# A change to a kernel

A Trainium2 kernel in Tile. Each change is traced through the code before it is run; then its result is given, and at the end why.

## The inputs

From the reference program:

~~~python
D_MODEL = 1024
BATCH = 1
SEQ = 1024
DEPTH = 2
DEC_BATCH = 1
DEC_SEQ = 64
PAST_LEN = 512
CHUNK = 64
N_EVEN = (DEPTH + 1) // 2
N_ODD = DEPTH // 2
EPS = 1e-6
ATTN_DIM = D_MODEL // 2
N_HEADS_A = 8
HEAD_DIM = ATTN_DIM // N_HEADS_A
N_KV_A = 2
GQA_REP = N_HEADS_A // N_KV_A
KV_DIM = N_KV_A * HEAD_DIM
N_IDX_HEADS = 8
IDX_DIM = 64
TOPK_MAX = 256
Q_BLOCK = 128
CONV_DIM = D_MODEL // 2
CONV_W = 3
SGU_DIM = D_MODEL
SGU_CHUNK = 128
N_SGU_GROUPS = 8
SGU_GROUP_CH = SGU_DIM // N_SGU_GROUPS
EVEN_SPLITS = (ATTN_DIM, KV_DIM, KV_DIM, ATTN_DIM, N_IDX_HEADS * IDX_DIM, IDX_DIM, N_IDX_HEADS,
               CONV_DIM, CONV_DIM, CONV_DIM, CONV_DIM)
EVEN_IN = sum(EVEN_SPLITS)
ODD_IN = 3 * SGU_DIM
kernel_name = "dsa_shortconv_sgu_streaming_step"
_drawn_inputs = setup_inputs
def setup_inputs(seed: int = 0) -> dict:
    key = jax.random.key(seed)
    k = jax.random.split(key, 21)
    def nrm(kk, shape, s):
        return jax.random.normal(kk, shape, jnp.float32) * s
    return {
        "x_prompt": nrm(k[0], (BATCH, SEQ, D_MODEL), 1.0),
        "x_sample": nrm(k[1], (DEC_BATCH, DEC_SEQ, D_MODEL), 1.0),
        "cache_a_k": nrm(k[2], (N_EVEN, DEC_BATCH, PAST_LEN, N_KV_A, HEAD_DIM), 1.0),
        "cache_a_v": nrm(k[3], (N_EVEN, DEC_BATCH, PAST_LEN, N_KV_A, HEAD_DIM), 1.0),
        "cache_a_kidx": nrm(k[4], (N_EVEN, DEC_BATCH, PAST_LEN, IDX_DIM), 1.0),
        "state_b_conv": nrm(k[5], (N_EVEN, DEC_BATCH, CONV_W - 1, CONV_DIM), 1.0),
        "c_prompt": nrm(k[6], (BATCH, D_MODEL), 1.0),
        "c_sample": nrm(k[7], (DEC_BATCH, D_MODEL), 1.0),
        "ada_w": nrm(k[8], (DEPTH, D_MODEL, 3 * D_MODEL), 0.5 * D_MODEL ** -0.5),
        "ada_b": nrm(k[9], (DEPTH, 3 * D_MODEL), 0.02),
        "norm_g": 1.0 + nrm(k[10], (DEPTH, D_MODEL), 0.02),
        "ev_w_in": nrm(k[11], (N_EVEN, D_MODEL, EVEN_IN), D_MODEL ** -0.5),
        "ev_conv_w": nrm(k[12], (N_EVEN, CONV_W, CONV_DIM), CONV_W ** -0.5),
        "ev_w_out": nrm(k[13], (N_EVEN, ATTN_DIM + CONV_DIM, D_MODEL), (ATTN_DIM + CONV_DIM) ** -0.5),
        "od_w_in": nrm(k[14], (N_ODD, D_MODEL, ODD_IN), D_MODEL ** -0.5),
        "od_ws": nrm(k[15], (N_ODD, N_SGU_GROUPS, SGU_CHUNK, SGU_CHUNK), 0.5 * SGU_CHUNK ** -0.5),
        "od_bs": 1.0 + nrm(k[16], (N_ODD, N_SGU_GROUPS, SGU_CHUNK), 0.1),
        "od_ln_g": 1.0 + nrm(k[17], (N_ODD, SGU_DIM), 0.02),
        "od_ln_b": nrm(k[18], (N_ODD, SGU_DIM), 0.02),
        "od_w_out": nrm(k[19], (N_ODD, SGU_DIM, D_MODEL), SGU_DIM ** -0.5),
        "final_g": 1.0 + nrm(k[20], (D_MODEL,), 0.02),
    }
def setup_inputs(seed=0):
    import zlib
    import numpy as np
    out = dict(_drawn_inputs(seed))
    spreads = {}
    factors = {'cache_a_k': 3.755,
     'cache_a_v': 2.982,
     'cache_a_kidx': 3.528,
     'state_b_conv': 2.891,
     'od_bs': 4.192,
     'od_ln_g': 2.877,
     'od_ln_b': 2.903,
     'final_g': 2.932}
    for name, (base, spread) in spreads.items():
        noise = np.random.default_rng([zlib.crc32(name.encode()), seed]).standard_normal(out[name].shape)
        drawn = base * np.exp(spread * noise) if base else spread * noise
        out[name] = __import__('jax').numpy.asarray(drawn.astype(out[name].dtype))
    for name, factor in factors.items():
        out[name] = (out[name] * factor).astype(out[name].dtype)
    return out
~~~

## The kernel

This version passes the check below. Parts that the changes do not touch are left out, as marked.

~~~python
from contextlib import ExitStack, contextmanager, nullcontext
from itertools import chain
import numpy as np
import concourse.bass as bass
import concourse.tile as tile
from concourse import mybir
F32 = mybir.dt.float32
F32R = mybir.dt.float32r
BF = mybir.dt.bfloat16
I32 = mybir.dt.int32
AF = mybir.ActivationFunctionType
OP = mybir.AluOpType
# ... lines 13 to 15 left out
KT = D // P
# ... lines 17 to 19 left out
TC = SEQ + 64
SO = SEQ
NBLK = SEQ // P
NS = PAST + DEC
# ... lines 24 to 31 left out
CW = 448
# ... lines 33 to 58 left out
COL = {j: n for n, j in enumerate(sum((g[0] for g in GROUPS), ()))}
# ... lines 60 to 66 left out
HW = 416
LAST_CHUNKS = ((0, HW), (HW, 2 * HW), (2 * HW, TC))
KH, Q = KT // 2, TC // 4
# ... lines 70 to 72 left out
class Trunk:
    def __init__(self, tc, ins, outs):
        self.tc, self.nc = tc, tc.nc
        self.i, self.o = ins, outs
# ... lines 77 to 79 left out
    def pool(self, name, side="left"):
        with self.tc.tile_pool(name=name, bufs=1, side=side, reuse_waits="tile") as p:
            yield p
# ... lines 83 to 87 left out
        return self.ps.tile([P, 512], F32, tag=tag, name=name, bufs={"pj": 2, "lg": 2, "pt": 2, "av": 1, "x": 1}[tag])
    def load(self, dst, src):
        self.lastload = self.nc.sync.dma_start(dst, src).ins
# ... lines 91 to 114 left out
    def ada_steps(self, l, u, raw, halt=False):
        nc = self.nc
        pt = self.bank("av", "ada_ps")
        for kt in range(KT):
            if kt:
                yield
# ... lines 121 to 125 left out
        if halt:
            yield
# ... lines 128 to 140 left out
    def ada_late(self, pool):
# ... lines 142 to 155 left out
        yield
        for i, (l, u) in enumerate(units):
            for k, _ in enumerate(self.ada_steps(l, u, lambda kt: halves[2 * i + kt // 4][:, kt % 4, :])):
                yield
# ... lines 160 to 162 left out
            yield
    def pace(self, after, n):
        with self.tc.issue_after(after):
# ... lines 166 to 170 left out
    def rstd_steps(self, name, w, *accs):
        nc = self.nc
        pt = self.bank("pt", name)
        n = len(pieces(w))
        for j, o in enumerate(pieces(w)):
            for i, acc in enumerate(accs):
# ... lines 177 to 181 left out
        yield
        for j, o in enumerate(pieces(w)):
            nc.tensor.transpose(pt[:, o:o + P], r[:, j:j + 1].to_broadcast([P, P]), self.ident)
        yield pt[:, 0:w]
    def weights(self, src, lo_eng="pool", pair=None, place=None):
# ... lines 187 to 190 left out
        self.load(raw, src)
        return self.weight_parts(raw, lo_eng, pair or (pool, n), place)
    def weight_parts(self, raw, lo_eng, pair, place=None):
# ... lines 194 to 199 left out
        nc.scalar.activation(hi, raw, AF.Copy)
        (nc.gpsimd if lo_eng == "pool" else nc.vector).tensor_sub(lo, raw, hi)
        return hi, lo
    def product(self, ps, w, c0, c1, kts=range(KT)):
        hi, lo = w
        mms = [(wt, at, kt) for kt in kts for wt, at in ((hi, self.ah), (hi, self.al), (lo, self.ah))]
        for n, (wt, at, kt) in enumerate(mms):
            last = self.nc.tensor.matmul(ps, wt[:, kt, :], at[:, kt, c0:c1], start=n == 0, stop=n == len(mms) - 1)
        return last.ins
    def steps(self, w, evac, chunks=range(NCH), n=2, tag=None):
        hi, lo = w
        k = 0
        for c in chunks:
# ... lines 213 to 216 left out
            for kt in range(KT):
                for i, (wt, at) in enumerate(((hi, self.ah), (hi, self.al), (lo, self.ah))):
                    if k and k % n == 0:
                        yield
                    k += 1
                    self.nc.tensor.matmul(ps, wt[:, kt, :], at[:, kt, a:b], start=kt == 0 and i == 0,
# ... lines 223 to 232 left out
    def split(self, hi, lo, src, lo_eng=None):
        self.lasthi = self.nc.scalar.activation(hi, src, AF.Copy).ins
        (lo_eng or self.nc.vector).tensor_sub(lo, src, hi)
    def startup(self, sp):
# ... lines 237 to 255 left out
        for kt in range(KT):
            sq = acc if kt == 0 else sp.tile([P, TC], F32, tag="hf0", name="sq0", bufs=2)
            for s in [slice(*c) for c in CHUNKS] if kt == KT - 1 else [slice(0, TC)]:
                nc.scalar.activation(sq[:, s], x[kt][:, s], AF.Square)
                if kt:
                    nc.vector.tensor_add(acc[:, s], acc[:, s], sq[:, s])
        nc.scalar.activation(self.cs[:, :, 0:2], self.ct, AF.Silu)
        def part(kt, ns=(0, 1), which=(0, 1, 2)):
            for i in which:
                wi, at = ((0, self.ah), (1, self.ah), (0, self.al))[i]
                for n in ns:
                    for c, (a, b) in enumerate(CHUNKS):
                        nc.tensor.matmul(first[n][c][:, 0:b - a], ws[n][wi][:, kt, :], at[:, kt, a:b],
# ... lines 269 to 272 left out
        def h(kts):
            hfs = []
            for kt in kts:
                hfs.append(sp.tile([P, TC], F32, tag="hf0", name="hf0", bufs=2))
                for out in (self.ah[:, kt, :], hfs[-1]):
                    for j, (a, b) in enumerate(((0, SEQ), (SEQ, TC))):
                        nc.scalar.activation(out[:, a:b], x[kt][:, a:b], AF.Identity, scale=self.modA[0][:, kt, j:j + 1],
                                             bias=self.mod[0][:, kt, j:j + 1])
            for kt, hf in zip(kts, hfs):
                if kt + 2 < KT:
                    scale(kt + 2)
                nc.vector.tensor_sub(self.al[:, kt, :], hf, self.ah[:, kt, :])
        with self.tc.manual_schedule(engines={mybir.EngineType.PE, mybir.EngineType.DVE, mybir.EngineType.Pool,
# ... lines 286 to 292 left out
            for c, tag in enumerate(("pj", "pj", "pt")):
                pt = self.bank(tag, "sums")
                a, b = CHUNKS[c]
                for j, o in enumerate(pieces(b - a)):
# ... lines 297 to 302 left out
            early = self.ada_steps(0, 0, lambda kt: raws[0][:, kt, :])
            for _ in range(4):
                next(early)
            for c, (a, b) in enumerate(CHUNKS):
                rb = self.bank("lg", "rstd0")
                for j, o in enumerate(pieces(b - a)):
                    nc.tensor.transpose(rb[:, o:o + P], rs[c][:, j:j + 1].to_broadcast([P, P]), self.ident)
                nc.scalar.activation(acc[:, a:b], rb[:, 0:b - a], AF.Copy)
            first = [[self.bank(t, "first") for t in ("pj", "pj", "lg")],
                     [self.bank(t, "first") for t in ("lg", "lg", "pt")]]
            ws = []
            for n, (pool, m) in enumerate(self.wslots):
                ws.append([pool.tile([P, KT, P], F32R, tag=f"w{p}{m}", name=f"w_{p}") for p in ("hi", "lo")])
            def w_split(n, a, b, eng):
                hi, lo = ws[n]
                nc.scalar.activation(hi[:, a:b, :], wraw[n][:, a:b, :], AF.Copy)
# ... lines 319 to 322 left out
            for _ in early:
# ... lines 324 to 347 left out
    def q_stack(self, pool, src, c0, w):
# ... lines 349 to 352 left out
        ev, od = src[0:64, :, c0:c0 + w], src[64:P, :, c0:c0 + w]
        nc.scalar.activation(s[0:64, :, 0, :], ev, AF.Copy)
        nc.gpsimd.tensor_sub(s[64:P, :, 0, :], ev, s[0:64, :, 0, :])
        nc.scalar.activation(s[64:P, :, 1, :], od, AF.Copy)
        nc.gpsimd.tensor_sub(s[0:64, :, 1, :], od, s[64:P, :, 1, :])
        return s
    def score_block(self, pool, n, lhs, nheads, kh, kl, wcol, out):
        nc = self.nc
        k, w = cut(n)
        for h in range(nheads):
            for c in range(k):
# ... lines 364 to 374 left out
                self.pace(mm.ins, 1)
    def scores(self, pool):
# ... lines 377 to 384 left out
        ps = self.bank("pt", "wis_ps")
# ... lines 386 to 391 left out
        nc.scalar.activation(kd[0][0:64, :], kiw[0:64, :], AF.Copy)
# ... lines 393 to 397 left out
        ks = [pool.tile([P, NS], F32R, name=f"ks{i}") for i in range(2)]
        self.split(ks[0][:, 0:PAST], ks[1][:, 0:PAST], raw)
        for i in range(2):
            nc.vector.tensor_copy(ks[i][:, PAST:NS], kd[i][:, SO:SO + DEC])
        for j, b in enumerate(SBLK):
# ... lines 403 to 408 left out
            else:
                st = self.q_stack(pool, self.qi, SO, DEC)
                self.score_block(pool, n, lambda h: st[:, h, :, :].rearrange("p e c -> p (e c)"), 4, ks[0], ks[1],
                                 lambda h: wis[:, h:h + 1], self.S[:, o:o + n])
                w = n // 2
                for c in range(2):
                    s = slice(o + c * w, o + (c + 1) * w)
                    other = pool.tile([P, 512], F32, tag="rel", name="other", bufs=3)
                    nc.scalar.activation(other[0:64, 0:w], self.S[64:P, s], AF.Copy)
                    nc.vector.tensor_add(self.S[0:64, s], self.S[0:64, s], other[0:64, 0:w])
                    nc.scalar.activation(self.S[64:P, s], self.S[0:64, s], AF.Copy)
    def topk(self, pool):
        nc = self.nc
        V = nc.vector
# ... lines 423 to 429 left out
        for j in range(NSB):
            n, k, p = SW[j], kk[j], slice(COL[j], COL[j] + 1)
            for i, x in enumerate((k - 1, n - k, 2 * k - n - 1, n + 1 - 2 * k)):
# ... lines 433 to 454 left out
        for j in sum((g[0] for g in GROUPS), ()):
            nc.scalar.activation(self.S[:, span(j)], self.S[:, span(j)], AF.Copy, scale=col(sgn, j))
# ... lines 457 to 462 left out
        V.tensor_tensor(flag, cv, limd, op=OP.is_le)
        exps = [2.0 ** e for e in (126, 64, 32, 16, 8, 4, 2, 1)]
        V.tensor_scalar(cand, tiny, exps[0], None, op0=OP.mult)
# ... lines 466 to 476 left out
        for i in range(len(exps) + steps):
            for n, p in enumerate(SPANS):
# ... lines 479 to 500 left out
        V.tensor_tensor(m, cv, limd, op=OP.is_le)
# ... lines 502 to 506 left out
    def masks(self, pool):
        nc = self.nc
        V, A = nc.vector, nc.scalar
# ... lines 510 to 513 left out
        def squares(n, bi, cum, p, sums):
            return A.activation(cum, bi, AF.Square, accum_out=sums[:, 1:2]).ins
        for j in range(NSB):
# ... lines 517 to 521 left out
            with self.tc.issue_after(square) if j else nullcontext():
# ... lines 523 to 526 left out
        for n, bi, cum, p, sums in rows:
# ... lines 528 to 530 left out
        for n, bi, *_ in rows:
            A.activation(bi, bi, AF.Copy, scale=MASK)
# ... lines 533 to 542 left out
    def logits(self, it, e, c):
# ... lines 544 to 557 left out
        pt = self.bank("lg", "logit_ps")
# ... lines 559 to 563 left out
        if c == k - 1:
            nc.scalar.activation(p, p, AF.Exp, scale=-1.0, bias=st[:, c:c + 1], accum_out=st[:, 2:3])
            nc.vector.reciprocal(st[:, 3:4], st[:, 2:3])
            self.lastnorm = nc.gpsimd.tensor_scalar(p, p, st[:, 3:4], 0.5, op0=OP.mult, op1=OP.mult).ins
    def transposes(self, pool, it, js):
        nc = self.nc
        n = self.keys_of(it)
        ps = [self.p[it, e][0] for e in range(1 if self.sample(it) else 2)]
        m = len(ps) * P
        pt = self.bank("pt", "p_ps")
# ... lines 574 to 576 left out
        for part in (full, [j for j in js if j not in full]):
# ... lines 578 to 580 left out
            for j in part:
                for i, p in enumerate(ps):
# ... lines 583 to 585 left out
            self.split(hi[0:r, x], lo[0:r, x], pt[0:r, x])
        return hi, lo
    def weighted(self, pool, it, js, parts):
# ... lines 589 to 595 left out
        for j in js:
            r = min(P, n - j * P)
            x = (j - js[0]) * m
            for i, part in enumerate(parts):
                self.lastav = nc.tensor.matmul(av[:, 0:m], self.vs[0:r, vbase + j, t // 2, :], part[0:r, x:x + m],
                                               start=j == 0 and i == 0, stop=(j + 1) * P >= n and i == 1).ins
        if (js[-1] + 1) * P >= n:
            low = self.cs.rearrange("p k c -> p (k c)")[0:64, :]
            nc.scalar.activation(low[:, 0:m], av[64:P, 0:m], AF.Copy)
# ... lines 605 to 607 left out
    def keys_values(self, pool, kt, vt):
        nc = self.nc
        for g in range(2):
            a, b = slice(64 * g, 64 * g + 64), slice(64 - 64 * g, P - 64 * g)
            self.split(self.kp[0][a, g, :], self.kp[1][a, g, :], kt[a, :], nc.gpsimd)
            for i in range(2):
                nc.scalar.activation(self.kp[i][b, g, :], self.kp[i][a, g, :], AF.Copy)
        for q in range(2):
# ... lines 616 to 620 left out
            for g in range(2):
                self.split(d[:, :, g, 0:64], d[:, :, g, 64:P], p4[:, :, g, :])
# ... lines 623 to 625 left out
        for g in range(2):
            self.split(d[:, :, g, 0:64], d[:, :, g, 64:P], r4[:, :, g, :], nc.gpsimd)
        pt = self.bank("pt", "vts_ps")
        nc.tensor.transpose(pt[0:DEC, 0:P], vt[:, SO:SO + DEC], self.ident)
        d = self.vs[0:DEC, 12, :, :]
        self.split(d[:, :, 0:64], d[:, :, 64:P], pt[0:DEC, 0:P].rearrange("p (g d) -> p g d", g=2))
    def exact_queries(self, dst, t, a, b, step):
        nc = self.nc
        for a in range(a, b, step):
            s = slice(a, a + step)
            for e in range(2):
                x, h, l = self.q[64 * e:64 * e + 64, t, s], slice(64 * e, 64 * e + 64), slice(64 - 64 * e, P - 64 * e)
                d = dst(e)
                nc.scalar.activation(d[h, s] if step > DEC else d[h], x, AF.Copy)
# ... lines 640 to 644 left out
    def sample_keys(self, pool):
        for g in range(2):
            raw = pool.tile([P, PAST], F32, tag="ptl", name="ckr", bufs=3)
            self.load(raw, self.i["ck"][g])
            self.split(self.kc[0][:, g, 0:PAST], self.kc[1][:, g, 0:PAST], raw, self.nc.gpsimd)
            for i in range(2):
                self.nc.scalar.activation(self.kc[i][:, g, PAST:NS], self.kp[i][:, g, SO:SO + DEC], AF.Copy)
# ... lines 652 to 667 left out
    def attend(self, pool, through, half):
        items = [(int(b[1]), "s") if isinstance(b, str) else (t, b) for t in range(4) for b in ORDER[t]]
        slots, first, pair = [], {}, []
        for i, it in enumerate(items):
# ... lines 672 to 680 left out
        waiting = []
        credit = 0.0
        for g in range(int(ahead[0][0]), len(slots) + LAG):
            if 0 <= g < len(slots):
# ... lines 685 to 687 left out
                if self.halved:
                    with self.tc.issue_after(self.lasthi), self.tc.issue_after(self.lastnorm):
# ... lines 690 to 710 left out
            if waiting and (len(waiting) > LAG or g >= len(slots)):
                it, js, parts = waiting.pop(0)
                self.weighted(pool, it, js, parts)
                if (js[-1] + 1) * P >= self.keys_of(it):
                    if it[1] == ORDER[it[0]][-1]:
                        through(it[0])
                    elif it == (3, ORDER[3][3]):
# ... lines 718 to 736 left out
    def layer0(self):
        nc = self.nc
        names = {(kind, t): n for n, (kind, t, _, _) in enumerate(even_tiles())}
# ... lines 740 to 742 left out
        def into(dst, f=AF.Copy):
# ... lines 744 to 746 left out
        def into_z(z):
            def evac(c, ps):
                a, b = CHUNKS[c]
                for d, e in ((a, min(b, SEQ)), (SEQ, b)):
                    if d < e:
                        o = 2 if d < SEQ else 4
                        nc.scalar.activation(z[:, o + d:o + e], ps[:, d - a:e - a], AF.Copy)
# ... lines 754 to 770 left out
        with ExitStack() as es:
# ... lines 772 to 783 left out
            with self.pool("index", "right") as ix:
# ... lines 785 to 798 left out
                def zs():
                    for c in range(NGZ):
                        fetch()
                        yield from self.steps(take(GZ, c), into(self.bo[:, c, :], AF.Silu), n=1, tag="pt")
                        yield
# ... lines 804 to 840 left out
            with self.pool("attn", "right") as ap:
# ... lines 842 to 865 left out
                def tiles():
                    while left:
                        kind, t = left[0]
                        while kind == GA and not (self.last if t == 3 else self.done >= t):
                            yield
# ... lines 871 to 873 left out
                        yield from self.steps(w, evacs[kind](t), n=1)
                        left.pop(0)
                        yield
# ... lines 877 to 904 left out
                with self.tc.manual_schedule(engines={mybir.EngineType.PE}):
                    self.queries(ap, 0)
                    for n in range(BEFORE):
                        if n == MASKS:
                            self.masks(ap)
                            with self.tc.issue_after(self.masked):
# ... lines 911 to 923 left out
    def spans(self, c):
        a, b = OUT_CHUNKS[c]
        m = min(max(SEQ - a, 0), b - a)
        return [(j, d, e) for j, (d, e) in enumerate(((0, m), (m, b - a))) if d < e]
    def out_split(self, c, k, eng=None):
        s = slice(*OUT_CHUNKS[c])
        self.split(self.ah[:, k, s], self.al[:, k, s], (self.q if k < 4 else self.bo)[:, k % 4, s], eng)
    def early_out(self, fetch):
        while not self.halved:
            yield
        while len(self.wo) < 2:
            fetch()
        ws = self.wo
        a, b = OUT_CHUNKS[0]
        self.early = [self.bank("pj", "op") for _ in range(2)]
        for n in range(KT + 2):
            if n < KT:
                self.out_split(0, OUT_KTS[n], self.nc.gpsimd if OUT_KTS[n] >= 4 else None)
            if n > 1:
                k = OUT_KTS[n - 2]
                for t in range(2):
                    for i, (wt, at) in enumerate(((0, self.ah), (0, self.al), (1, self.ah))):
                        self.nc.tensor.matmul(self.early[t][:, 0:b - a], ws[t][wt][:, k, :], at[:, k, a:b],
                                              start=n == 2 and i == 0, stop=n == KT + 1 and i == 2)
                        yield
    def out_projection(self, ws, after):
# ... lines 950 to 952 left out
        for c in range(NCH):
# ... lines 954 to 957 left out
            for t in range(KT):
                early = c == 0 and t < 2
                ps = self.early[t] if early else self.bank(tags[0], "op")
                tags = tags[1:] + tags[:1]
                if not early:
                    self.product(ps[:, 0:w], ws[t], a0, b0, OUT_KTS)
# ... lines 964 to 966 left out
                if t == 0:
                    nc.scalar.activation(acc, x[:, t, :], AF.Square)
                else:
                    sq = self.tmp.tile([P, CW], F32, tag="sq", name="sq", bufs=2)[:, 0:w]
                    self.lastsq = nc.scalar.activation(sq, x[:, t, :], AF.Square).ins
                    if t < KT - 1 or c < NCH - 1:
                        nc.gpsimd.tensor_add(acc, acc, sq)
                if c and t == 1:
                    after(c - 1, self.rstd("rstd", *accs[c - 1]))
            accs.append((w, acc) if c < NCH - 1 else (w, acc, sq))
            self.load(self.spill[:, :, a0:b0], x)
        return self.rstd_steps("rstd", *accs[-1])
    def h1(self, c, rb):
        nc = self.nc
        a0, b0 = OUT_CHUNKS[c]
        x, w = self.xc[c], b0 - a0
        for kt in range(KT):
            t = self.tmp.tile([P, CW], F32, tag="t1", name="t1", bufs=2)[:, 0:w]
            nc.vector.tensor_mul(t, x[:, kt, :], rb)
            for j, a, b in self.spans(c):
                sc, sh = self.modA[1][:, kt, j:j + 1], self.mod[1][:, kt, j:j + 1]
                nc.gpsimd.tensor_scalar(x[:, kt, a:b], t[:, a:b], sc, sh, op0=OP.mult, op1=OP.add)
                nc.scalar.activation(self.ah[:, kt, a0 + a:a0 + b], t[:, a:b], AF.Identity, scale=sc, bias=sh)
            nc.vector.tensor_sub(self.al[:, kt, a0:b0], x[:, kt, :], self.ah[:, kt, a0:b0])
    def final(self, c, rb):
        nc = self.nc
        x = self.xc[c]
        for kt in range(KT):
            nc.vector.scalar_tensor_tensor(x[:, kt, :], x[:, kt, :], self.fg[:, kt:kt + 1], rb,
                                           op0=OP.mult, op1=OP.mult)
            if kt % 2 and c == NCH - 1:
                self.load(self.o["y"][:, kt - 1:kt + 1, slice(*LAST_CHUNKS[c])], x[:, kt - 1:kt + 1, :])
        if c < NCH - 1:
            self.load(self.o["y"][:, :, slice(*LAST_CHUNKS[c])], x)
    def half_pieces(self):
        out = []
        for q in range(2):
            a, b = 2 * q * Q, (2 * q + 1) * Q
            cuts = {0, Q}
            for o, _ in OUT_CHUNKS:
                cuts |= {o - x for x in (a, b) if 0 < o - x < Q}
            cuts = sorted(cuts)
            def at(col):
                c = max(c for c in range(NCH) if OUT_CHUNKS[c][0] <= col)
                return c, col - OUT_CHUNKS[c][0]
            out += [(q * Q + d, e - d, at(a + d), at(b + d)) for d, e in zip(cuts, cuts[1:])]
        return sorted(out, key=lambda p: max(p[2][0], p[3][0]))
    def sums(self):
        V = self.nc.vector
        for _, n, (c1, o1), (c2, o2) in self.half_pieces():
            b11, b21 = (self.xc[c1][:, k:k + KH, o1:o1 + n] for k in (0, KH))
            b12, b22 = (self.xc[c2][:, k:k + KH, o2:o2 + n] for k in (0, KH))
            V.tensor_sub(b11, b12, b11)
            V.tensor_sub(b12, b22, b12)
            V.tensor_sub(b22, b22, b11)
            V.tensor_sub(b21, b21, b22)
    def sum_parts(self, ts):
        for o, n, (c1, o1), (c2, o2) in self.half_pieces():
            for t in ts:
                c, k, d = {1: (c1, 0, o1), 3: (c2, 0, o2), 2: (c2, KH, o2), 4: (c1, KH, o1)}[t]
                if t == 4:
                    e = o // Q * 2 * Q + Q + o % Q
                    hi, lo = (x[:, 0:KH, e:e + n] for x in (self.ah, self.al))
                else:
                    hi, lo = (x[:, :, o:o + n] for x in self.T[t])
                self.split(hi, lo, self.xc[c][:, k:k + KH, d:d + n])
    def quarter(self, name, q):
        if name[0] == "T" and name != "T4":
            return [x[:, :, q * Q:(q + 1) * Q] for x in self.T[int(name[1])]]
        k, o = {"B11": (0, 0), "B21": (KH, 0), "B22": (KH, Q), "T4": (0, Q)}[name]
        o += 2 * q * Q
        return [x[:, k:k + KH, o:o + Q] for x in (self.ah, self.al)]
    def pair_weights(self, s1, s2, early=False):
        nc = self.nc
        pool = self.wslots[0][0]
        (a11, a21), (a12, a22) = ([r[:, i] for i in range(2)] for r in (
            pool.tile([P, 2, KH, P], F32, tag=f"raw{n}", name="p_raw") for n in range(2)))
        for a, s in ((a11, s1[:, 0:KH]), (a21, s2[:, 0:KH]), (a22, s2[:, KH:KT]), (a12, s1[:, KH:KT])):
            self.load(a, s)
        def parts(src):
            self.turn += 1
            w = pool.tile([P, 2, KH, P], F32R, tag=("whi0", "wlo0", "whi1", "wlo1")[self.turn % 4], name="p_w")
            nc.scalar.activation(w[:, 0], src, AF.Copy)
            nc.gpsimd.tensor_sub(w[:, 1], src, w[:, 0])
            return w
        def total(n, f, x, y):
            t = self.l1.tile([P, KH, P], F32, tag=f"S{n}", name="p_s")
# ... lines 1054 to 1073 stand in the diff
            self.nc.tensor.matmul(ps, w[:, p, k, :], at[:, k, :], start=i == 0, stop=i == len(mms) - 1)
    def pair(self, t, dst, f, done=None, mid=None):
        nc = self.nc
        V = nc.vector
        w1 = self.i["w1"]
        ws = list(self.pair_weights(w1[t], w1[t + 1]))
        d1, d2 = dst
        for n, (w, b) in enumerate(zip(ws, ("B11", "B21", "T2", "T3", "T1", "T4", "B22"))):
            for q in range(2):
                tag = ("pj", "lg", "pt")[n % 3]
                ps = self.ps.tile([P, 512], F32, tag=tag, name="st", bufs=2)[:, 0:Q]
                self.quarter_product(ps, w, *self.quarter(b, q))
                s1, s2 = (slice(o, o + Q) for o in (2 * q * Q, (2 * q + 1) * Q))
                x11, x12, x21, x22 = d1[:, s1], d1[:, s2], d2[:, s1], d2[:, s2]
                def finish(k, s):
                    y = dst[k][:, s]
                    nc.scalar.activation(y, y, f)
                    if done:
                        done(y, k, s)
                if n == 0:
                    nc.scalar.activation(x12, ps, AF.Copy)
                elif n == 1:
                    V.tensor_add(x11, x12, ps)
                    finish(0, s1)
                elif n == 2:
                    V.tensor_add(x12, x12, ps)
                elif n == 3:
                    V.tensor_add(x21, x12, ps)
                elif n == 4:
                    V.tensor_add(x22, x21, ps)
                    finish(1, s2)
                    V.tensor_add(x12, x12, ps)
                elif n == 5:
                    V.tensor_add(x21, x21, ps)
                    finish(1, s1)
                else:
                    V.tensor_add(x12, x12, ps)
                    finish(0, s2)
            if n == 3 and mid:
                mid()
    def rows(self, v, t):
        nc = self.nc
        vt = self.vtok[t // 4]
        s = slice(t % 4 * P, (t % 4 + 1) * P)
        for a in range(2):
            pt = self.ps.tile([P, 512], F32, tag="av" if a else "x", name="v_ps", bufs=1)
            for n in range(4):
                nc.tensor.transpose(pt[:, n * P:(n + 1) * P], v[:, (4 * a + n) * P:(4 * a + n + 1) * P], self.ident)
            nc.vector.tensor_copy(vt[:, 4 * a:4 * a + 4, s], pt.rearrange("p (b c) -> p b c", c=P))
        ps = self.ps.tile([P, 512], F32, tag="x", name="vs_ps", bufs=1)
        nc.tensor.transpose(ps[0:DEC, 0:P], v[:, SO:SO + DEC], self.ident)
        nc.vector.tensor_copy(vt[0:DEC, NBLK, s], ps[0:DEC, 0:P])
    def layernorm(self, n):
        nc = self.nc
        r = slice(0, P) if n < NBLK else slice(0, DEC)
        st = self.small.tile([P, 2, 6], F32, tag="bn", name="bn", bufs=2)
        mv = self.small.tile([P, 4], F32, tag="mv", name="mv", bufs=2)
        for i in range(2):
            nc.vector.bn_stats(st[r, i, :], self.vtok[i][r, n, :])
        nc.vector.bn_aggr(mv[r, 0:2], st[r])
        nc.vector.tensor_scalar(mv[r, 2:3], mv[r, 1:2], EPS, None, op0=OP.add)
        nc.gpsimd.tensor_tensor(mv[r, 2:3], mv[r, 2:3], self.nhalf[r, 0:1], op=OP.pow)
        nc.vector.scalar_tensor_tensor(mv[r, 3:4], mv[r, 0:1], -1.0, mv[r, 2:3], op0=OP.mult, op1=OP.mult)
        for i in range(2):
            v = self.vtok[i][r, n, :]
            nc.scalar.activation(v, v, AF.Identity, scale=mv[r, 2:3], bias=mv[r, 3:4])
    def spatial(self, g, gs, times):
        nc = self.nc
        vt, c = self.vtok[g // 4], slice(g % 4 * P, (g % 4 + 1) * P)
        pt = [self.ps.tile([P, 512], F32, tag="pj" if g % 2 else "lg", name="sgu_ps", bufs=2) for _ in range(2)]
        for n in range(NBLK):
            nc.tensor.matmul(pt[n // 4][:, (n % 4) * P:(n % 4 + 1) * P], vt[:, n, c], self.wm[:, g, :],
                             start=True, stop=True)
        ps = self.ps.tile([P, 512], F32, tag="x" if g % 2 else "av", name="sgus_ps", bufs=1)
        nc.tensor.matmul(ps[:, 0:DEC], vt[0:DEC, NBLK, c], self.wm[0:DEC, g, 0:DEC], start=True, stop=True)
        parts = [(slice(a * 512, a * 512 + 512), pt[a].rearrange("p (b c) -> p b c", c=P),
                  self.bs[:, g, None, :].to_broadcast([P, 4, P])) for a in range(2)]
        n = g
        for s, p, b in (*parts, (slice(SO, SO + DEC), ps[:, 0:DEC], self.bs[:, g, 0:DEC])):
            y = gs[:, s]
# ... lines 1154 to 1162 left out
    def layer1(self, es):
        nc = self.nc
        i = self.i
        w1 = i["w1"]
        r1 = es.enter_context(self.pool("sums", "right"))
        self.T = {t: [r1.tile([P, KH, 2 * Q], F32R, tag=f"T{t}{x}", name=f"T{t}{x}") for x in "hl"] for t in (1, 2, 3)}
        def ring(n):
            return r1.tile([P, TC], F32, tag=f"ring{n}", name="ring")
        v = [ring(n) for n in range(2)]
        def gelu(t):
            def evac(c, ps):
                nc.scalar.activation(v[t][:, slice(*CHUNKS[c])], ps, AF.Gelu_apprx_tanh)
            return evac
        two = [self.weights(w1[t]) for t in range(2)]
        with self.tc.manual_schedule(engines={mybir.EngineType.PE}):
            for n, _ in enumerate(self.steps(two[0], gelu(0), (0,), n=1)):
                if n in RSTD:
                    rb = next(self.late)
        self.h1(NCH - 1, rb)
        self.sums()
        for t, cs in ((0, (1,)), (1, (0, 1)), (0, (2,)), (1, (2,))):
            self.project(two[t], gelu(t), cs)
        with self.tc.issue_after(self.lastsq):
            self.sum_parts((2, 3, 1))
            self.sum_parts((4,))
        self.resid.close()
        r2 = self.l1 = es.enter_context(self.pool("l1", "right"))
        self.vtok = [r2.tile([P, NBLK + 1, D // 2], F32, tag=f"v{x}", name=f"vtok{x}") for x in range(2)]
        misc = r2.tile([P, 4, D], F32, tag="misc", name="misc")
        lng, lnb = misc[:, 0], misc[:, 1]
        self.wm, self.bs = (misc[:, k].rearrange("p (g c) -> p g c", g=KT) for k in (2, 3))
        ones = r2.tile([P, P], F32, name="ones2")
        nc.gpsimd.memset(ones, 1.0)
        self.lngb = self.small.tile([P, 2, KT], F32, name="lngb")
        with self.tc.issue_after(self.lastload):
            self.load(lng[0:DEC], i["ln_g"].partition_broadcast(DEC))
            self.load(lnb[0:DEC], i["ln_b"].partition_broadcast(DEC))
            for k, n in enumerate(("ln_g", "ln_b")):
                self.load(self.lngb[:, k, :], i[n].rearrange("(k p) -> p k", p=P))
            self.load(self.wm, i["ws"])
            self.load(misc[:, 3], i["bs"].partition_broadcast(P))
        nc.gpsimd.affine_select(out=self.wm, in_=self.wm, compare_op=OP.is_ge, fill=0.0, base=0,
                                pattern=[[0, KT], [1, P]], channel_multiplier=-1)
        def transposes(t, v):
            def mid():
                for n in range(2):
                    self.rows(v[n], t + n)
            return mid
        for t in range(2, KT, 2):
            mid = transposes(t - 2, v)
            v = [ring((t + n) % 4) for n in range(2)]
            self.pair(t, v, AF.Gelu_apprx_tanh, mid=mid)
        gsa = [ring(n) for n in range(2)]
        mid = transposes(KT - 2, v)
        def mix():
            mid()
            for a in range(2):
                ps = self.ps.tile([P, 512], F32, tag="av" if a else "x", name="r_ps", bufs=1)
                nc.tensor.matmul(ps, ones, misc[:, 2, a * 512:a * 512 + 512], start=True, stop=True)
                for g in range(4 * a, 4 * a + 4):
                    nc.vector.scalar_tensor_tensor(self.bs[:, g, :], ps[:, g % 4 * P:(g % 4 + 1) * P],
                                                   self.lngb[:, 1, g:g + 1], self.bs[:, g, :], op0=OP.mult, op1=OP.add)
            for n in (NBLK, *range(NBLK)):
                self.layernorm(n)
            for h in range(2):
                x = slice(h * 512, h * 512 + 512)
                nc.vector.tensor_mul(lng[0:DEC, x], lng[0:DEC, x], self.vtok[h][0:DEC, NBLK, :])
            nc.vector.tensor_add(lng[0:DEC], lng[0:DEC], lnb[0:DEC])
            self.load(self.o["cv"], lng[0:DEC])
        self.pair(KT, gsa, AF.Silu, mid=mix)
        gsa += [ring(n) for n in range(2, 4)]
        self.pair(KT + 2, gsa[2:], AF.Silu)
        for g in range(4):
            self.spatial(g, gsa[g], True)
        gsb = r2.tile([P, 4, TC], F32, tag="v0", name="gsb")
        gs = gsa + [gsb[:, n, :] for n in range(4)]
        for g in range(4, KT):
            self.spatial(g, gs[g], False)
        misc = r2.tile([P, 4 * D], F32, tag="misc", name="x0")
        x0 = misc[:, 0:KT * HW].rearrange("p (k c) -> p k c", k=KT)
        self.load(x0, self.spill[:, :, 0:HW])
# ... lines 1244 to 1250 stand in the diff
    def last_projection(self, gs, r1, r2, misc, x0):
        nc = self.nc
        V = nc.vector
        wo = self.i["wo1"]
        h = [slice(0, HW), slice(HW, 2 * HW)]
        ah, al = self.ah, self.al
        T = {t: [r1.tile([P, KH, HW], F32R, tag=f"T{o}{x}", name=f"U{t}{x}") for x in "hl"]
             for t, o in ((1, 2), (2, 3), (3, 1))}
        bs = {"T1": T[1], "T2": T[2], "T3": T[3]}
        for n, k, c in (("B11", 0, 0), ("T4", 0, 1), ("B21", KH, 0), ("B22", KH, 1)):
            bs[n] = [x[:, k:k + KH, h[c]] for x in (ah, al)]
        def parts(n, k, src, spans=((0, HW),)):
            for a, b in spans:
                self.split(*(x[:, k, a:b] for x in bs[n]), src[:, a:b])
        b11, b12 = ([gs[k][:, x] for k in range(KH)] for x in h)
        b21, b22 = ([gs[KH + k][:, x] for k in range(KH)] for x in h)
        for span in ((0, Q), (Q, HW)):
            for k in range(KH):
                parts("B11", k, b11[k], (span,))
# ... lines 1270 to 1291 stand in the diff
        x1 = cut(p1, 0, KT * HW).rearrange("p (k c) -> p k c", k=KT)
        self.load(x1, self.spill[:, :, h[1]])
        first = [cut(p1, (KT + n) * HW, HW) for n in range(3)] + [cut(misc, KT * HW, HW)]
        p2 = r2.tile([P, 4608], F32, tag="v0", name="x2")
        w = TC - 2 * HW
        x2 = cut(p2, 0, KT * w).rearrange("p (k c) -> p k c", k=KT)
        self.load(x2, self.spill[:, :, s])
        o = KT * w
        acc = [cut(p2, o, HW), cut(p2, o + HW, HW), cut(p2, o + 2 * HW, w)]
        sqs = [cut(p2, o + 2 * HW + w + n * HW, HW) for n in range(2)]
        self.xc = xc = [x0, x1, x2]
        begun = [False] * NCH
        def square(c, t, add=True):
            x = xc[c][:, t, :]
            if not begun[c]:
                begun[c] = True
                nc.scalar.activation(acc[c], x, AF.Square)
                return
            sqs.reverse()
            sq = sqs[0][:, 0:x.shape[-1]]
            nc.scalar.activation(sq, x, AF.Square)
            if add:
                nc.gpsimd.tensor_add(acc[c], acc[c], sq)
            return sq
        def residual(t, c, d):
            x = xc[c][:, t, :]
            V.scalar_tensor_tensor(x, d, self.mod[1][:, 16 + t, 0:1], x, op0=OP.mult, op1=OP.add)
            square(c, t)
        for p in range(KH):
            ws = list(self.pair_weights(wo[2 * p], wo[2 * p + 1], True))
            if p % 2:
                ring = [r1.tile([P, TC], F32, tag=f"ring{n}", name="d") for n in range(2)]
                ds = [x[:, y] for x in ring for y in h]
# ... lines 1325 to 1353 stand in the diff
            for x in "hl":
                wt = r1.tile([P, 2, KT, P], F32R, tag=f"T{o}{x}", name="w_1")
                places.append([wt[:, 0], wt[:, 1]])
        ws = [self.weights(wo[t], ("pool", "dve")[t % 2], place=places[t] if t < KT - 1 else None) for t in range(KT)]
        tags = ["pj", "pj", "lg", "lg"]
        for t in range(KT):
            ps = self.ps.tile([P, 512], F32, tag=tags[t % 4], name="op", bufs=2)
            self.product(ps[:, 0:w], ws[t], 2 * HW, TC)
            for j, a, b in ((0, 0, SEQ - 2 * HW), (1, SEQ - 2 * HW, w)):
                V.scalar_tensor_tensor(x2[:, t, a:b], ps[:, a:b], self.mod[1][:, 16 + t, j:j + 1],
                                       x2[:, t, a:b], op0=OP.mult, op1=OP.add)
            sq = square(2, t, t < KT - 1)
            if t in (1, 2):
                self.final(t - 1, self.rstd("rstd", HW, acc[t - 1]))
        self.final(NCH - 1, self.rstd("rstd", w, acc[2], sq))
    def run(self):
        with ExitStack() as es:
            self.ps = es.enter_context(self.tc.tile_pool(name="ps", bufs=1, space=PSUM))
            self.cons = es.enter_context(self.pool("cons"))
            self.small = self.cons
            acts = es.enter_context(self.pool("acts"))
            self.ah = acts.tile([P, KT, TC], F32R, name="ah")
            self.al = acts.tile([P, KT, TC], F32R, name="al")
            w = es.enter_context(self.pool("w"))
            self.wslots = [(w, 0), (w, 1)]
            self.constants()
            with self.pool("held", "right") as self.held:
                self.layer0()
                self.resid = es.enter_context(ExitStack())
                self.tmp = self.resid.enter_context(self.pool("tmp"))
                xp = self.resid.enter_context(self.pool("resid"))
                xc = {c: xp.tile([P, KT, OUT_CHUNKS[c][1] - OUT_CHUNKS[c][0]], F32, name=f"x{c}") for c in (2, 0, 1)}
                self.xc = [xc[c] for c in range(NCH)]
                dp = es.enter_context(self.tc.tile_pool(name="spill", bufs=1, space=bass.MemoryType.DRAM))
                self.spill = dp.tile([P, KT, TC], F32, name="spill")
                def residual(cs):
                    with self.tc.issue_after(self.lastload):
                        for c in cs:
                            self.load(self.xc[c], self.i["x"][:, :, slice(*OUT_CHUNKS[c])])
                with self.pool("wo", "right") as wp:
                    for t in range(KT - 1, len(self.wo) - 1, -1):
                        for x in ("hi", "lo"):
                            wp.tile([P, KT, P], F32R, tag=f"w{x}{t}", name="place")
                    ws = list(self.wo)
                    for t in range(len(ws), KT):
                        ws.append(self.weights(self.i["wo0"][t], "dve", (wp, t)))
                        if t == 3:
                            residual([0])
                    residual(range(1, NCH))
                    with self.tc.issue_after(self.lastav):
                        self.late = self.out_projection(ws, self.h1)
            self.layer1(es)
def kernel(**inputs):
    import concourse.bacc as _bacc
    from concourse.bass_utils import run_bass_kernel_spmd as _run
    a = {n: np.asarray(v) for n, v in inputs.items()}
    f = np.float32
    def wtiles(w, spans):
        out = np.zeros((len(spans), P, w.shape[0] // P, P), f)
        for n, (c0, cw) in enumerate(spans):
            out[n, :, :, :cw] = w[:, c0:c0 + cw].reshape(-1, P, cw).transpose(1, 0, 2)
        return out
    def feat(v):
        return np.ascontiguousarray(v.reshape(-1, P).T)
    x = np.zeros((TC, D), f)
    x[:SEQ] = a["x_prompt"][0]
    x[SO:SO + DEC] = a["x_sample"][0]
    adaw = np.empty((2, 6, P, KT, 512), f)
    adab = np.empty((2, 24, P), f)
    for l in range(2):
        for u in range(6):
            cols = (np.r_[u * 256:u * 256 + 256, D + u * 256:D + u * 256 + 256] if u < 4
                    else np.arange(2 * D + (u - 4) * 512, 2 * D + (u - 3) * 512))
            adaw[l, u] = a["ada_w"][l][:, cols].reshape(KT, P, 512).transpose(1, 0, 2)
            adab[l, 4 * u:4 * u + 4] = a["ada_b"][l][cols].reshape(4, P)
    ck = a["cache_a_k"][0, 0].transpose(1, 2, 0)
    cki = a["cache_a_kidx"][0, 0].T
    ins = {
        "x": np.ascontiguousarray(x.T.reshape(KT, P, TC).transpose(1, 0, 2)),
        "c": np.ascontiguousarray(np.stack([feat(a["c_prompt"][0]), feat(a["c_sample"][0])], -1)),
# ... lines 1434 to 1446 left out
        "ws": np.ascontiguousarray(a["od_ws"][0].transpose(2, 0, 1)),
# ... lines 1448 to 1453 left out
    ai = {n: nc.dram_tensor(f"in_{n}", v.shape, F32, kind="ExternalInput").ap() for n, v in ins.items()}
# ... lines 1455 to 1457 left out
    r = _run(nc, [{f"in_{n}": v for n, v in ins.items()}], core_ids=[0]).results[0]
# ... lines 1459 to 1468 left out
~~~

## The check

Each version is built for the chip and then run in the instruction-level simulator with its race detector on. The run must end, and the outputs must be finite and agree with the reference within bounds. A version can fail by a data race, a semaphore race, a deadlock, NaN or inf, wrong values, a read of memory that it has not written, or a refusal by the build. The simulator fills memory that was never written with NaN and refuses most reads of bytes that still belong to an earlier tile. Tile gives a tile its slot at its first write; tiles of one tag take their slots in the order in which the code first writes them, while other ready work may be reordered; a deadlock over slots is found when the kernel is built.

## Change 1, to the kernel above

~~~diff
--- before.py
+++ after.py
@@ -1054,20 +1054,24 @@
             f(t, x, y)
             return t
         V = nc.vector
-        yield parts(a11)
-        if not early:
-            yield parts(a12)
         t1 = total(0, V.tensor_add, a21, a22)
+        t2 = total(1, V.tensor_sub, t1, a11)
         if early:
+            yield parts(a11)
             yield parts(t1)
             yield parts(a12)
-        t2 = total(1, V.tensor_sub, t1, a11)
-        yield parts(t2)
-        yield parts(total(2, V.tensor_sub, a11, a21))
-        if not early:
+            yield parts(total(2, V.tensor_sub, a12, t2))
+            yield parts(t2)
+            yield parts(total(0, V.tensor_sub, a11, a21))
+            yield parts(a22)
+        else:
+            yield parts(a11)
+            yield parts(a12)
+            yield parts(t2)
+            yield parts(total(2, V.tensor_sub, a11, a21))
             yield parts(t1)
-        yield parts(a22)
-        yield parts(total(0, V.tensor_sub, a12, t2))
+            yield parts(a22)
+            yield parts(total(0, V.tensor_sub, a12, t2))
     def quarter_product(self, ps, w, hi, lo):
         mms = [(0, at, k) for k in range(KH) for at in (hi, lo)] + [(1, hi, k) for k in range(KH)]
         for i, (p, at, k) in enumerate(mms):
@@ -1244,7 +1248,7 @@
         tmp = r2.tile([P, 4, TC], F32, tag="v1", name="u")
         for n, t in enumerate((*range(KT + 4, 2 * KT, 2), *range(2 * KT, 3 * KT, 2))):
             def times(src, k, s):
-                nc.vector.tensor_mul(gs[t % KT + k][:, s], gs[t % KT + k][:, s], src)
+                self.lasttimes = nc.vector.tensor_mul(gs[t % KT + k][:, s], gs[t % KT + k][:, s], src).ins
             self.pair(t, [tmp[:, n % 2 * 2 + k, :] for k in range(2)],
                       AF.Silu if t < 2 * KT else AF.Gelu_apprx_tanh, done=times)
         self.last_projection(gs, r1, r2, misc, x0)
@@ -1270,22 +1274,28 @@
         for k in range(KH):
             V.tensor_sub(b11[k], b12[k], b11[k])
             parts("T1", k, b11[k])
-        for ks in ((0, 1), (3, 2)):
-            for k in ks:
-                parts("B21", k, b21[k])
-                parts("B22", k, b22[k])
-            for k in ks:
-                V.tensor_sub(b12[k], b22[k], b12[k])
-                V.tensor_sub(b22[k], b22[k], b11[k])
+        def two(k):
+            for n, src in (("B21", b21), ("B22", b22)):
+                parts(n, k, src[k])
+        def differences(k):
+            V.tensor_sub(b12[k], b22[k], b12[k])
+            V.tensor_sub(b22[k], b22[k], b11[k])
+        for f in (two, differences):
+            for k in (0, 1):
+                f(k)
+        with self.tc.issue_after(self.lasttimes):
+            for k in (3, 2):
+                two(k)
+            for k in (3, 2):
+                differences(k)
+            for k in range(KH):
                 parts("T2", k, b22[k])
-            for k in ks:
+            for k in range(KH):
                 parts("T3", k, b12[k])
+            for k in range(KH):
                 V.tensor_sub(b21[k], b21[k], b22[k])
                 parts("T4", k, b21[k])
         s = slice(2 * HW, TC)
-        with self.tc.issue_after(self.lasthi):
-            for t in range(KT):
-                self.split(ah[:, t, s], al[:, t, s], gs[t][:, s])
         def cut(t, o, w):
             return t[:, o:o + w]
         p1 = r2.tile([P, 4608], F32, tag="v1", name="x1")
@@ -1325,29 +1335,30 @@
             else:
                 ds = first
             x11, x12, x21, x22 = ds
-            for n, (wt, b) in enumerate(zip(ws, ("B11", "T1", "B21", "T2", "T3", "T4", "B22"))):
+            for n, (wt, b) in enumerate(zip(ws, ("B11", "T1", "B21", "B22", "T2", "T3", "T4"))):
                 ps = self.ps.tile([P, 512], F32, tag=("pj", "lg", "pt")[n % 3], name="st", bufs=2)[:, 0:HW]
                 self.quarter_product(ps, wt, *bs[b])
-                if n == 0:
-                    nc.scalar.activation(x12, ps, AF.Copy)
-                elif n == 1:
-                    nc.scalar.activation(x22, ps, AF.Copy)
+                if n in (0, 1, 3):
+                    copied = nc.scalar.activation({0: x12, 1: x22, 3: x21}[n], ps, AF.Copy).ins
                 elif n == 2:
                     V.tensor_add(x11, x12, ps)
                     residual(2 * p, 0, x11)
-                elif n == 3:
+                elif n == 4:
                     V.tensor_add(x12, x12, ps)
-                elif n == 4:
-                    V.tensor_add(x21, x12, ps)
-                    V.tensor_add(x12, x12, x22)
-                    V.tensor_add(x22, x21, x22)
+                elif n == 5:
+                    V.tensor_add(x21, x21, x22)
+                    V.tensor_add(x21, x21, x12)
+                    V.tensor_add(x12, x12, ps)
+                    V.tensor_add(x22, x22, x12)
+                    residual(2 * p, 1, x21)
                     residual(2 * p + 1, 1, x22)
-                elif n == 5:
-                    V.tensor_add(x21, x21, ps)
-                    residual(2 * p + 1, 0, x21)
                 else:
                     V.tensor_add(x12, x12, ps)
-                    residual(2 * p, 1, x12)
+                    residual(2 * p + 1, 0, x12)
+            if p == 0:
+                with self.tc.issue_after(copied):
+                    for t in range(KT):
+                        self.split(ah[:, t, s], al[:, t, s], gs[t][:, s])
         ring = [r1.tile([P, TC], F32R, tag=f"ring{n}", name="w_1")[:, 0:KT * P] for n in (2, 3)]
         places = [[x.rearrange("p (k c) -> p k c", k=KT) for x in ring]]
         for o in (2, 3, 1):
~~~

### Trace

1. Hunks in order.
 - `pair_weights`: `t1` and `t2` (tags S0, S1) are built first. The early order becomes a11, t1, a12, a12-t2 (S2), t2, a11-a21 (S0), a22. The other branch keeps its weight order.
 - `times` stores `self.lasttimes`.
 - `last_projection` regroups B21, B22, T2, T3 and T4, partly under `issue_after(self.lasttimes)`. The split of columns 832..1087 leaves this place.
 - The product loop takes B11, T1, B21, B22, T2, T3, T4, with new sums. The column split moves to the end of p == 0, under `issue_after(copied)`. It touches ah, al, the ring tiles and the tile of tag v0.

2. Non-early weights. The order yielded is a11, a12, t2, a11-a21, t1, a22, a12-t2. `pair` zips these with B11, B21, T2, T3, T1, T4, B22, as before. S0 holds t1, read by t2 and `parts(t1)`, and both are written before the second `total(0, ...)`. Its new tile waits for those readers. The next call's t1 waits for the previous call's `parts(a12-t2)`, which needs only earlier products. Nothing runs backwards.

3. Early weights and algebra. Let P1=a11·B11, P5=t1·T1, P2=a12·B21, P3=(a12-t2)·B22, P6=t2·T2, P7=(a11-a21)·T3, P4=a22·T4, where the stored T4 is B21-T2. By n:
 - 0: x12=P1.
 - 1: x22=P5.
 - 2: x11=P1+P2, which is C11, residual (2p, 0).
 - 3: x21=P3.
 - 4: x12=P1+P6.
 - 5: x21=P3+P5, then plus P1+P6, which is C12. Then x12=P1+P6+P7, and x22=P5+x12, which is C22.
 - 6: x12=P1+P6+P7+P4.

 Check of C21: P1+P6+P7 leaves a21·B11 plus a22·T2, and a22·(B21-T2) turns this into a21·B11+a22·B21. C12 goes to residual (2p, 1), C22 to (2p+1, 1) and C21 to (2p+1, 0). All four match. In n == 5 `x21 += x12` is written before `x12 += ps`, so it takes the older value, as needed. Each vector instruction has at most one tensor input from PSUM, which the Trainium skill's PSUM page demands.

4. S0 in the early branch: does a11-a21 destroy t1 too soon? `parts(t1)` and `t2` both read t1 before `total(0, V.tensor_sub, a11, a21)` in code, and a fresh tile of that tag waits for the older one's release. That closes it.

5. The differences. For k = 0, 1: both `two` calls run before `differences`, so B21 and B22 parts read originals. `b12[k] = b22[k] - b12[k]` comes before `b22[k] -= b11[k]`, and b11 already holds T1 = B12-B11. So b12 holds T3 and b22 holds T2. For k = 3, 2 the same order holds inside the block. T2 parts read b22, T3 parts read b12, then `b21 -= b22` and T4. B21's parts read b21 earlier. All four k are covered by each `range(KH)`.

6. `issue_after(self.lasttimes)`: could it be unset or close a cycle? The last call to `times` in the last pair is at n == 6, q == 1, through `finish(0, s2)`, and the loop has run before `last_projection`. The edges fall on vector instructions only. `lasttimes` depends on the last pair's matmuls, its evacuation and Silu/Gelu; none needs T2..T4 of the new tiles. Those new tiles reuse tags T1..T3, released by that same last pair. No cycle follows.

7. Columns s = 832..1087: are the sources intact when read? `gs[0..3]` lie in ring0..ring3 and `gs[4..7]` in gsb, tag v0. The b11..b22 views stop at column 832, so no value in s is overwritten in place. For p = 0 `ds = first`, in p1 and misc: p1 ends at 4576 of 4608 columns and misc at 3744 of 4096. Ring0 and ring1 are retaken at p = 1, and ring2 and ring3 after the loop; the split stands in code before both. The first product of s comes in the final `for t in range(KT)`.

8. Tag v0 is the sharper point. `p2 = r2.tile([P, 4608], F32, tag="v0", name="x2")` and its load now stand in code before the splits that read gsb. Does the load overwrite gsb, or does everything stop? The slot is given at the first write, and gsb's release depends on all its accessors, those traced later included. The weights show the same shape: with four tags, the fifth of seven `parts` is traced before the first product reads the tile it replaces. So the load of x2 waits for the splits of gs[4..7], and no bytes are lost.

9. Does that wait close a cycle? The chain is: load of x2 and `acc[...]` wait for gsb, gsb waits for the splits, the scalar half of the splits waits for `copied`. At p = 0 `copied` is the last rebinding, n == 3, writing x21 from PSUM. It needs the a12-t2 weights, the B22 parts, p1's slot (tmp's release after `times`) and a bank of tag pj. Bank n = 3 is the second of two pj buffers in this trip, and n = 0 is evacuated by a copy to x12. None of these lies in p2.

10. The n == 2 `residual(0, 0, x11)` calls `square`, which writes `acc[0]`, inside p2, on the scalar engine. It stands in code before `copied`. Likewise the load of x2 stands on the sync queue before the loads of wo for p = 0. If either queue had to keep code order, the build would find a deadlock. No `manual_schedule` surrounds this region, so the scheduler may place ready work (the weight loads, then `copied`, then the splits) ahead of those blocked instructions. The vector part of the residual writes x0, not p2, and is not held. The Pool additions into acc wait, while `parts` on Pool can go first. So the chain has an order that completes.

11. The later trips. p = 1 writes ring0/ring1 after the splits have released gsa[0], gsa[1]. p = 2 reuses `first` after p = 0's residual readers. Each accumulator's first visit in code writes it through `begun`: acc[0] at n == 2, acc[1] at n == 5 of p = 0. The order of t within a column changes only the order of summation, since `add` stays true for those columns.

12. Weighing. Values agree, every read has an earlier writer, and each new operand is legal. The riskiest access is the late read of gsb beneath x2's tag. It is closed by the release depending on all accessors and by `copied` needing nothing from p2; what remains is a possible slot deadlock if blocked work were not overtaken. The forecast is a pass.

Verdict before the run: it passes the check (chance of passing: 74 in 100).

### Result

The version passed the check. It also gave the right result on a Trainium2 chip.

## Why change 1 passed

A near version deadlocked:

~~~text
DeadlockException: Deadlock detected!
Tile x2_11272 (needed by I-11273, InstDMACopy from kernel.py::90) is waiting for a slot of tag 'v0' of pool 'l1' (bufs=1); all of that tag's slots are held by gsb_9626.
Tile d_11455 (needed by I-11470, InstActivation from kernel.py::1342) is waiting for a slot of tag 'ring0' of pool 'sums' (bufs=1); all of that tag's slots are held by ring_8920.
Tile d_11456 (needed by I-11484, InstActivation from kernel.py::1342) is waiting for a slot of tag 'ring1' of pool 'sums' (bufs=1); all of that tag's slots are held by ring_8921.
[cut]
~~~

From that version to this one:

~~~diff
--- before.py
+++ after.py
@@ -1320,5 +1320,5 @@
             sqs.reverse()
             sq = sqs[0][:, 0:x.shape[-1]]
-            self.lastsq = nc.scalar.activation(sq, x, AF.Square).ins
+            nc.scalar.activation(sq, x, AF.Square)
             if add:
                 nc.gpsimd.tensor_add(acc[c], acc[c], sq)
@@ -1340,5 +1340,5 @@
                 self.quarter_product(ps, wt, *bs[b])
                 if n in (0, 1, 3):
-                    nc.scalar.activation({0: x12, 1: x22, 3: x21}[n], ps, AF.Copy)
+                    copied = nc.scalar.activation({0: x12, 1: x22, 3: x21}[n], ps, AF.Copy).ins
                 elif n == 2:
                     V.tensor_add(x11, x12, ps)
@@ -1356,6 +1356,6 @@
                     V.tensor_add(x12, x12, ps)
                     residual(2 * p + 1, 0, x12)
-            if p == 1:
-                with self.tc.issue_after(self.lastsq):
+            if p == 0:
+                with self.tc.issue_after(copied):
                     for t in range(KT):
                         self.split(ah[:, t, s], al[:, t, s], gs[t][:, s])
~~~

The weakest place is the new tile under tag `v0`. `p2 = r2.tile([P, 4608], F32, tag="v0", name="x2")` cannot get its slot until every reader of gsb is done, and the splits of `gs[4..7]` come later in the code. They therefore must not wait for anything that needs p2. By the language's rule, `issue_after` puts an edge only on the block's instructions that run on the anchor's engine. Here that is the scalar half of each split, and `copied` is the anchor. At p == 0 the last `copied` is the n == 3 copy into `x21`, a slice of p1. It needs weights, B22 parts, a PSUM bank and p1, and nothing in p2 or in the new tiles of ring0 and ring1.

The near version placed the splits after p == 1 behind `self.lastsq`. That Square writes `sq`, a slice of p2, so x2 waited for gsb, gsb for the splits, and the splits for a write into x2. The message prints the first link: x2_11272 waits while gsb_9626 holds `v0`. A second cycle ran through the rings. The p == 1 activations into d_11455 and d_11456 waited for ring_8920 and ring_8921, which the splits of `gs[0]` and `gs[1]` still had to read, while `lastsq` needed those results. The message names the holders; the closing edge through `lastsq` is read from the code.

The trace in hindsight. Steps 8 and 9 decided it: gsb is released only after the late splits, and `copied` needs nothing in p2. Steps 7 and 11 closed the ring0 and ring1 side, since the splits stand before the p = 1 tiles; the near run shows that side does matter. Recounted, p1 ends at 11·416 = 4576 of 4608 and misc at 9·416 = 3744 of 4096. Step 10 assumed that ready weight loads and scalar work may pass blocked instructions; the successful build settles that for this code. The deadlock doubt left in step 12 is settled the same way.

To carry over. When late readers of an old tile are tied by `issue_after` to an anchor, check that the anchor neither writes nor depends on a tile waiting for that old tile's slot, for each tag whose old tile those readers touch.
